# A change to a kernel

A Trainium2 kernel in raw Bass. Each change is traced through the code before it is run; then its result is given, and at the end why.

## The inputs

From the reference program:

~~~python
D_MODEL = 1024
BATCH = 1
SEQ = 256
DEPTH = 2
N_HEADS = 8
HEAD_DIM = 64
QK_WIDTH = 2 * N_HEADS * HEAD_DIM
V_WIDTH = N_HEADS * 2 * HEAD_DIM
Q_BLOCK = 128
ATTN_SCALE = HEAD_DIM ** -0.5
CONV_WIDTH = 31
D_FF = 3584
N_EXPERTS = 8
TOP_K = 2
PLE_DIM = 256
N_EVEN = (DEPTH + 1) // 2
N_ODD = DEPTH // 2
NORM_EPS = 1e-6
LN_EPS = 1e-5
kernel_name = 'hybrid_diffattn_conformer_moe_ple'
~~~

The reference program's inputs, by name, type and shape:

~~~text
x: float32 [1, 256, 1024]
p: float32 [2, 1, 256, 256]
mix_norm_g: float32 [2, 1024]
ffn_norm_g: float32 [2, 1024]
attn_w_qkv: float32 [1, 1024, 3072]
attn_w_o: float32 [1, 1024, 1024]
attn_g_q: float32 [1, 2, 64]
attn_g_k: float32 [1, 2, 64]
attn_lam_q1: float32 [1, 64]
attn_lam_k1: float32 [1, 64]
attn_lam_q2: float32 [1, 64]
attn_lam_k2: float32 [1, 64]
attn_g_sub: float32 [1, 128]
conv_w_pw1: float32 [1, 1024, 2048]
conv_b_pw1: float32 [1, 2048]
conv_w_dw: float32 [1, 31, 1024]
conv_b_dw: float32 [1, 1024]
conv_ln_g: float32 [1, 1024]
conv_ln_b: float32 [1, 1024]
conv_w_pw2: float32 [1, 1024, 1024]
conv_b_pw2: float32 [1, 1024]
ffn_w_gate: float32 [1, 1024, 3584]
ffn_w_up: float32 [1, 1024, 3584]
ffn_w_down: float32 [1, 3584, 1024]
moe_w_router: float32 [1, 1024, 8]
moe_b_router: float32 [1, 8]
moe_w_gate: float32 [1, 8, 1024, 3584]
moe_w_up: float32 [1, 8, 1024, 3584]
moe_w_down: float32 [1, 8, 3584, 1024]
ple_w_proj: float32 [2, 256, 1024]
ple_norm_g: float32 [2, 1024]
ple_gate_norm_g: float32 [2, 1024]
ple_w_gate: float32 [2, 1024, 1024]
~~~

## The kernel

This version passes the check below. Parts that the changes do not touch are left out, as marked.

~~~python
from contextlib import ExitStack
import concourse.bass as bass
from concourse import mybir
F32 = mybir.dt.float32
F32R = mybir.dt.float32r
I32 = mybir.dt.int32
ACT = mybir.ActivationFunctionType
ALU = mybir.AluOpType
AX = mybir.AxisListType.X
# ... lines 10 to 19 stand in the diff
            attn_lam_q1, attn_lam_k1, attn_lam_q2, attn_lam_k2, attn_g_sub,
            conv_w_pw1, conv_b_pw1, conv_w_dw, conv_b_dw, conv_ln_g, conv_ln_b,
            conv_w_pw2, conv_b_pw2, ffn_w_gate, ffn_w_up, ffn_w_down,
            moe_w_router, moe_b_router, moe_w_gate, moe_w_up, moe_w_down,
            ple_w_proj, ple_norm_g, ple_gate_norm_g, ple_w_gate, out):
    _, S, D = x.shape
    T = S // P
    KT = D // P
# ... lines 28 to 30 left out
    H = attn_w_o.shape[1] // P
    HD = P // 2
    TAPS = conv_w_dw.shape[1]
    NQKV = attn_w_qkv.shape[2] // CW
    NO = D // CW
# ... lines 36 to 39 left out
    EXTRA = P // 4
# ... lines 41 to 56 left out
    U_PW1 = U_GATE0 + 4 * NO
    U_PW2 = U_PW1 + 16
    U_MOE = U_PW2 + 4 * NO
# ... lines 60 to 65 left out
    with ExitStack() as ctx:
        def sb(name, shape, dt=F32, to=ctx):
            return to.enter_context(nc.sbuf_tensor(name, shape, dt))
        def sem(name):
            return ctx.enter_context(nc.semaphore(name))
        ring = sb("weight_ring", [P, RING, 2 * UNIT])
        whi = sb("weight_hi", [P, SPLIT, UNIT], F32R)
        wlo = sb("weight_lo", [P, SPLIT, UNIT], F32R)
        xres = sb("residual", [P, T, D])
        ident = sb("identity", [P, P])
        iota = sb("iota", [P, P])
        ones = sb("ones", [P, P])
        vecs = sb("column_vectors", [P, 96])
        small = sb("small", [P, 160])
        rbias = sb("router_bias", [P, NE])
        jpos = sb("job_positions", [P, T, NCOL])
        jgate = sb("job_gates", [P, T, NCOL])
        jtab = sb("job_table", [1, NCOL + 2], I32)
# ... lines 84 to 93 stand in the diff
        pnat1, = overlay(("p_rows_1", [P, T, 2 * P], F32))
        sb("late_region", [P, 2 * HW + KT * EXTRA + S])
        hhi, = overlay(("h_rows_hi", [P, T, D], F32R))
        xn = sb("normed", [P, T, D])
        ahi, alo = overlay(("act_hi", [P, KT, S], F32R), ("act_lo", [P, KT, S], F32R))
        prob, amix, amixT, ident_r, mask_r = overlay(("prob", [P, 3, 2, 3 * P], F32), ("mixed_prob", [P, 2, 3 * P], F32),
                                    ("mixed_prob_T", [P, 2, 3 * P], F32),
                                    ("identity_r", [P, P], F32R), ("mask_r", [P, P], F32R))
        xehi, xelo, hlo = overlay(("job_act_hi", [P, KT, P], F32R), ("job_act_lo", [P, KT, P], F32R),
                                  ("h_rows_lo", [P, T, D], F32R))
        sb("act_region", [P, 2 * KT * S])
        v_sb, qT, kT = overlay(("values", [P, T, D], F32), ("q_T", [P, H, S], F32),
                               ("k_T", [P, H, S], F32))
        sg, hid, hThi, hTlo, ysb, sel, selg, selT = overlay(
# ... lines 108 to 111 left out
        _, hTf, _, selgl, _, hidl, sell = overlay(
# ... lines 113 to 115 left out
            ("extra_hidden", [P, HW], F32), ("extra_one_hot", [P, T, EXTRA], F32R))
        _, scratch = overlay(("before_scratch", [P, 2 * T * CW], F32), ("table_scratch", [P, 2 * T * CW], F32))
        xe = sg[:, 1, :].rearrange("p (k n) -> p k n", k=KT)
# ... lines 119 to 135 stand in the diff
        ssq = small[:, 142:146]
        extra_pos = small[:, 146:148]
        hsq, hstd, hrstd = small[:, 8:24], small[:, 24:40], small[:, 40:56]
        neglam, lamsum, lamexp = small[:, 56:57], small[:, 57:59], small[:, 59:61]
        gsub = small[:, 61:62]
        mx, nmx = small[:, 64:68], small[:, 68:80]
        psum_e, pinv = small[:, 80:92], small[:, 92:96]
        logits = small[:, 96:112].rearrange("p (t e) -> p t e", t=T)
# ... lines 144 to 152 stand in the diff
        unit_used = sem("unit_used")
        consts_in = sem("consts_in")
        late_in = sem("late_in")
# ... lines 156 to 161 left out
        vecsT_ready = sem("vecsT_ready")
# ... lines 163 to 208 left out
        rdiag_done = sem("rdiag_done")
        rbc_ready = sem("rbc_ready")
        rbc_done = sem("rbc_done")
# ... lines 212 to 221 stand in the diff
        csq_done = sem("csq_done")
        var_ready = sem("var_ready")
        cstd_done = sem("cstd_done")
# ... lines 225 to 277 left out
            def to(self, n):
                while self.next < n:
                    self.one(self.next, self.j)
                    self.next += 1
        class Order:
            def __init__(self, eng, s):
                self.eng, self.s, self.n = eng, s, 0
            def add(self, ins):
                ins.then_inc(self.s, 1)
                self.n += 1
                return self.n
            def wait(self, n):
                self.eng.wait_ge(self.s, n)
            def step(self, ins):
                self.wait(self.add(ins))
# ... lines 293 to 296 left out
        def _(sp):
            def load(piece, src, j, kt=4):
                slot = piece % RING
                if piece >= RING:
                    sp.wait_ge(lo_done, after(2 * (piece - RING) + 2, JOB, j))
                dst = ring[:, slot, :].rearrange("p (t n) -> p t n", t=kt)
                sp.dma_start(dst, src).then_inc(piece_in[slot], 16)
# ... lines 304 to 307 left out
            def feed_forward(first, wg, wu, wd, j=None, proj=None):
                def rows(at, s):
# ... lines 310 to 312 left out
                at = first
                for s in range(STEPS):
                    columns(at, wg, s, j)
                    at += 2
                    if s:
                        rows(at, s - 1)
                        at += 2
                    columns(at, wu, s, j)
                    at += 2
                if proj is not None:
# ... lines 323 to 331 stand in the diff
                    for i in range(UNITS[s] // 2):
                        at = s * GW + i * 2 * P
                        load(first + DOWN[s] // 2 + i, wd[at:at + 2 * P, :].rearrange("(t p) n -> p t n", p=P), j, 2)
                for s in range(3):
                    wide(GATE[s], wg, s)
                    if s:
                        rows(s - 1)
                    wide(UP[s], wu, s)
                columns(first + GATE[3] // 2, wg, STEPS - 1, j)
                columns(first + UP[3] // 2, wu, STEPS - 1, j)
                rows(2)
# ... lines 343 to 351 stand in the diff
            for c in range(NO):
                columns((U_WO + 4 * c) // 2, wo, c)
            feed_forward(U_FFN // 2, ffn_w_gate[0], ffn_w_up[0], ffn_w_down[0],
# ... lines 355 to 357 left out
            for i, c in enumerate((0, 2, 1, 3)):
                columns((U_PW1 + 4 * i) // 2, wpw1, c)
# ... lines 360 to 362 left out
            sp.wait_ge(tab_done, 1)
            _, jobs = job_counts(sp)
            def weights_of(column):
                e = sp.snap(sp.value_load(jtab[0:1, column], min_val=0, max_val=NE - 1))
# ... lines 367 to 374 left out
            for c in range(NO):
                for t in range(T):
                    sp.wait_ge(out_ready, T * c + t + 1)
                    sp.dma_start(out[0, t * P:(t + 1) * P, c * CW:(c + 1) * CW],
                                 xres[:, t, c * CW:(c + 1) * CW]).then_inc(stored, 16)
            sp.wait_ge(stored, 16 * NO * T)
        @block.gpsimd
        def _(pool):
            pool.memset(ident[:, :], 0.0).then_inc(pool_seq, 1)
            pool.memset(mask[:, :], 0.0).then_inc(pool_seq, 1)
            pool.memset(ones[:, :], 1.0).then_inc(pool_seq, 1)
# ... lines 386 to 394 left out
            for i, src in enumerate((attn_lam_q1, attn_lam_k1, attn_lam_q2, attn_lam_k2)):
                pool.dma_start(lamv[:, i, :], src.broadcast_to([P, HD])).then_inc(late_in, 16)
            pool.dma_start(wr[:, :, :], moe_w_router[0].rearrange("(t p) e -> p t e", p=P)).then_inc(late_in, 16)
            pool.dma_start(rbias[:, :], moe_b_router.broadcast_to([P, NE])).then_inc(late_in, 16)
            def embedding_inputs(i):
# ... lines 400 to 402 left out
                pool.dma_start(gbc[:, :], ple_norm_g[i:i + 1, :].broadcast_to([P, D])).then_inc((p_in, g_in)[i], 16)
# ... lines 404 to 406 left out
            pool.dma_start(cT[:, 0:4, 0:2 * P], conv_b_pw2[0:1, :].rearrange("a (c n) -> a c n", c=4)
                           .broadcast_to([P, 4, 2 * P])).then_inc(b_in, 16)
            pool.wait_ge(alo_done, 24)
            pool.dma_start(ysb[:, :], ffn_norm_g[1:2, :].broadcast_to([P, D])).then_inc(g_in, 16)
# ... lines 411 to 413 left out
        def _(pe):
            def wait_unit(u, j):
                pe.wait_ge(lo_done, after(u + 1, JOB, j))
# ... lines 417 to 420 left out
            def linear_unit(u, i, banks, tiles, j=None, ah=ahi, al=alo):
                wait_unit(u, j)
                s = u % SPLIT
                for k in range(2):
                    kt = 2 * i + k
                    cols = slice(k * CW, (k + 1) * CW)
                    for t in range(tiles):
                        rows = slice(t * P, (t + 1) * P)
# ... lines 429 to 477 left out
            def feed_forward(u0, n0, j, job, side, gap=0):
# ... lines 479 to 501 left out
                side(STEPS)
                hidden_transpose(n0 + STEPS, T, job)
                side(STEPS + 1)
# ... lines 505 to 514 stand in the diff
                transpose_half(xn, half)
            for c in range(NQKV):
                if c >= 2:
                    pe.wait_ge(chunk_free, c - 1)
                for i in range(4):
# ... lines 520 to 522 left out
                    if i == 1 and 1 <= c <= 4:
# ... lines 524 to 526 left out
                        for t in range(T):
                            for h in range(4):
                                last = pe.transpose(ps[:, 4 + t, h * P:(h + 1) * P],
                                                    xn[:, t, h * P:(h + 1) * P], ident[:, :])
# ... lines 531 to 586 left out
            def p_project(u, j, i):
                pe.wait_ge(pTlo_done, i + 1)
                for k in range(2):
                    wait_unit(u + k, j)
                    s = (u + k) % SPLIT
                    for t in range(T):
                        if j is None and k == 0 and t == 1:
                            pe.wait_ge(hTlo_done, STEPS)
                        for half in range(2):
                            rows, cols = slice(t * P, (t + 1) * P), slice(half * CW, (half + 1) * CW)
# ... lines 597 to 620 left out
            for c in range(4):
                pe.wait_ge(chunk_free, C_PW1 + c - 1)
                for i in range(4):
# ... lines 624 to 627 left out
                    for k in range(2):
                        kt = 2 * i + k
                        for b in range(4):
                            cols = slice(k * CW + b * P, k * CW + (b + 1) * P)
# ... lines 632 to 638 left out
                if c == 0:
                    pe.wait_ge(rdiag_done, 1)
                    for t in range(T):
# ... lines 642 to 662 stand in the diff
                last = pe.matmul(ps[:, 3, 0:S], ones[:, :], csq[:, b, :], start=b == 0, stop=b == KT - 1)
            last.then_inc(var_ready, 1)
            linear(U_PW2, C_PW2, NO, 5, update=4)
            x_transpose(4, 1)
            for t in range(T):
                rows = slice(t * P, (t + 1) * P)
                for kt in range(KT):
                    pe.wait_ge(alo_done, 24 + kt // 2 + 1)
                    for a in (ahi, alo):
                        last = pe.matmul(ps[:, 0, 2 * t * NE:2 * (t + 1) * NE], a[:, kt, rows], wr2[:, kt, :],
                                         start=kt == 0 and a is ahi, stop=kt == KT - 1 and a is alo)
# ... lines 674 to 676 left out
            pe.matmul(ps[:, 1, 0:NE], upper[:, :], m[:, 0, :], start=True, stop=True)
# ... lines 678 to 707 left out
            def light_job(j):
                halves = [slice(half * LIGHT, (half + 1) * LIGHT) for half in range(2)]
                def step(n):
                    return after(GROUPS + n, GROUPS, j)
                def wait_raw(u):
                    slot = (u // 2) % RING
                    pe.wait_ge(piece_in[slot], after(16 * (u // 2 // RING + 1), 16 * (JOB // 2 // RING), j))
                def wide_unit(u, lhs, bank, first, last):
# ... lines 716 to 719 left out
                    ins.then_inc(lo_done, 1)
                def narrow_unit(u, i, bank):
# ... lines 722 to 727 left out
                    ins.then_inc(lo_done, 1)
# ... lines 729 to 768 left out
            def small_job(j):
                def step(n):
                    return after(GROUPS + n, GROUPS, j)
# ... lines 772 to 792 left out
                def small_down(s):
                    pe.wait_ge(ghTlo_done, step(s + 1))
                    for kt in range(UNITS[s]):
                        rows = slice(kt * P, (kt + 1) * P)
# ... lines 797 to 820 left out
            def big_job(j):
# ... lines 822 to 824 left out
                def wide_unit(unit, hi, lo, banks, first, last):
                    pe.wait_ge(big_lo_done, unit + 1)
# ... lines 827 to 831 left out
                def narrow_unit(unit, i, bank):
                    pe.wait_ge(big_lo_done, unit + 1)
# ... lines 834 to 839 left out
                def extra_linear(unit, s, i, at):
# ... lines 841 to 851 left out
                    ins.then_inc(lo_done, 1)
                def extra_down(unit, s, kt):
# ... lines 854 to 859 left out
                    ins.then_inc(lo_done, 1)
# ... lines 861 to 887 left out
                def down_section(s):
# ... lines 889 to 891 left out
                    def main(kt):
                        rows = slice(kt * P, (kt + 1) * P)
# ... lines 894 to 948 left out
                for half in range(2):
# ... lines 950 to 952 left out
                    for t in range(T):
                        rows, cols = slice(t * P, (t + 1) * P), slice(half * CW, (half + 1) * CW)
# ... lines 955 to 970 left out
        def _(act):
            def split_hi(u, j):
                act.wait_ge(piece_in[(u // 2) % RING],
# ... lines 974 to 976 left out
                act.activation(whi[:, u % SPLIT, :], raw(u), ACT.Copy).then_inc(hi_done, 1)
            split = Splitter(split_hi)
            own = Order(act, act_seq)
            rows = [(V_MIX, mix_norm_g, 16), (V_FFN, ffn_norm_g, 16), (V_PLEG, ple_gate_norm_g, 16),
                    (V_BPW1, conv_b_pw1, 16), (V_BDW, conv_b_dw, 8), (V_LNG, conv_ln_g, 8),
                    (V_LNB, conv_ln_b, 8)]
            for at, src, n in rows:
                act.dma_start(kT[at:at + n, 0, 0:P], src.rearrange("l (c n) -> (l c) n", n=P)
                              ).then_inc(consts_in, 16)
            for at, src in ((V_GQ, attn_g_q), (V_GK, attn_g_k)):
                act.dma_start(kT[at:at + 1, 0, 0:P], src.rearrange("l c n -> l (c n)")).then_inc(consts_in, 16)
            act.dma_start(kT[V_GSUB:V_GSUB + 1, 0, 0:P], attn_g_sub).then_inc(consts_in, 16)
# ... lines 989 to 993 left out
            def root(r):
                act.wait_ge(sum_done, r)
                act.activation(std, ssum, ACT.Sqrt, bias=eps, scale=1.0 / D).then_inc(std_done, 1)
# ... lines 997 to 1007 left out
            act.activation(xn[:, 0, :], xres[:, 0, :], ACT.Square, accum_out=ssum[:, 0:1]).then_inc(first_a, 1)
            act.wait_ge(first_a, 1)
            act.wait_ge(first_d, 1)
            act.activation(std, ssum, ACT.Sqrt, bias=eps, scale=1.0 / D).then_inc(first_std, 1)
# ... lines 1012 to 1014 left out
            def qk_transposed(c):
                act.wait_ge(qkT_ready, c + 1)
                dst, gain = (qT, V_GQ) if c < 2 else (kT, V_GK)
                for t in range(T):
                    ins = act.activation(dst[:, 4 * (c % 2):4 * (c % 2) + 4, t * P:(t + 1) * P],
                                         ps[:, 4 + t, :].rearrange("p (h n) -> p h n", h=4), ACT.Copy,
                                         scale=vecs[:, gain:gain + 1])
                ins.then_inc(qkT_done, 1)
            for c in range(NQKV):
                q = U_QKV + 4 * c + 3
                pair = ps[:, 2 * (c % 2):2 * (c % 2) + 2, :]
                if c < 4:
# ... lines 1027 to 1030 left out
                    act.activation(xn[:, :, CW:D], pair, ACT.Square).then_inc(qk_sq, 1)
                    act.wait_ge(qk_ssq, c + 1)
                    act.activation(hstd, hsq, ACT.Sqrt, bias=eps, scale=1.0 / HD).then_inc(qk_std, 1)
                    split.to(q + 6)
                    qk_transposed(c)
                else:
                    split.to(q + 4)
                    act.wait_ge(unit_used, q + 1)
                    act.activation(v_sb[:, :, (c - 4) * CW:(c - 3) * CW], pair, ACT.Copy).then_inc(v_done, 1)
            act.activation(ident_r[:, :], ident[:, :], ACT.Copy)
            act.activation(mask_r[:, :], mask[:, :], ACT.Copy).then_inc(mask_r_done, 1)
            act.wait_ge(late_in, 16 * N_LATE)
            act.activation(wr2[:, :, 0:NE], wr[:, :, :], ACT.Copy).then_inc(wr_done, 1)
            act.wait_ge(lam_part, 1)
            act.activation(lamexp, lamsum, ACT.Exp).then_inc(lam_part, 1)
            def exps(h):
# ... lines 1047 to 1049 left out
                for t in range(T):
                    for c in range(2):
                        i = 4 * (h % 3) + 2 * t + c
                        keys = slice(0, P) if t == 0 else slice(P, 3 * P)
                        ins = act.activation(prob[:, h % 3, c, keys], ps[:, 2 * (h % 2) + c, keys], ACT.Exp,
                                             scale=HD ** -0.5, bias=nmx[:, i:i + 1],
                                             accum_out=psum_e[:, i:i + 1])
                ins.then_inc(exp_done, 1)
            def head_out(h):
# ... lines 1059 to 1062 left out
                own.wait(n)
                act.activation(xn[:, :, h * P:(h + 1) * P],
                               ps[:, 6 + h % 2, 0:S].rearrange("p (t n) -> p t n", t=T),
                               ACT.Copy).then_inc(o_done, 1)
            split.to(U_WO + 4)
            exps(0)
            for h in range(H):
# ... lines 1070 to 1074 left out
                act.activation(amixT[:, h % 2, :], ps[:, 4 + h % 2, 0:3 * P], ACT.Copy).then_inc(amT_done, 1)
# ... lines 1076 to 1078 left out
            act.activation(hstd, hsq, ACT.Sqrt, bias=eps, scale=1.0 / P).then_inc(on_step, 1)
            for half in range(2):
                hi_half(4, half, lambda kt: gsub)
            def feed_forward(u0, n0, j, job):
                u = u0
                def hidden_hi(n):
                    act.wait_ge(hT_ready, after(n, STEPS, job))
                    act.activation(hThi[:, :, :], ps[:, 2:4, :], ACT.Copy).then_inc(hThi_done, 1)
# ... lines 1087 to 1113 left out
            act.activation(pThi[:, :, :], ps[:, 4, :].rearrange("p (k n) -> p k n", k=2),
                           ACT.Copy).then_inc(pThi_done, 1)
# ... lines 1116 to 1118 left out
            def embed_root(i, u_proj, j):
# ... lines 1120 to 1124 left out
                act.activation(hstd[:, 0:2], hsq[:, 0:2], ACT.Sqrt, bias=eps, scale=1.0 / D).then_inc(e_std, 1)
            def gate_sigmoid(i, c, q, j):
# ... lines 1127 to 1129 left out
                for t in range(T):
                    act.activation(sgm[:, t, :], ps[:, 4 + 2 * c + t, :], ACT.Sigmoid,
                                   scale=rstd[:, t:t + 1]).then_inc(sgm_done, 1)
# ... lines 1133 to 1160 left out
            act.activation(xn[:, 1, S:2 * S], ps[:, 4, 0:S], ACT.Copy).then_inc(rbc_done, 1)
            def sigmoids(cc):
                act.wait_ge(glu_in, cc + 1)
                for b in range(4):
                    ch = 4 * cc + b
# ... lines 1166 to 1194 stand in the diff
                act.wait_ge(cent_done, b + 1)
                act.activation(csq[:, 4 * b:4 * b + 4, :], cy[:, 4 * b:4 * b + 4, :],
                               ACT.Square).then_inc(csq_done, 1)
            act.wait_ge(var_ready, 1)
            act.activation(xn[:, 0, CW:CW + S], ps[:, 3, 0:S], ACT.Sqrt, bias=lneps,
                           scale=1.0 / D).then_inc(cstd_done, 1)
            for b in range(KT):
                act.wait_ge(cn_done, b // 2 + 1)
                act.activation(csq[:, b, :], cy[:, b, :], ACT.Silu, bias=vecs[:, V_LNB + b:V_LNB + b + 1],
                               scale=vecs[:, V_LNG + b:V_LNG + b + 1]).then_inc(cs_done, 1)
                if b % 2:
                    act.wait_ge(cs_done, b + 1)
                    act.activation(ahi[:, b - 1:b + 1, :], csq[:, b - 1:b + 1, :], ACT.Copy).then_inc(ahi_done, 1)
# ... lines 1208 to 1213 left out
            for t in range(T):
                act.wait_ge(hf_done, t + 1)
                act.activation(hhi[:, t, :], hrow[:, t, :], ACT.Copy).then_inc(hhi_done, 1)
            act.wait_ge(r_step, 1)
            act.activation(small[:, 140:142], small[:, 138:140], ACT.Exp).then_inc(r_step, 1)
            def gather_hi(n, j):
                for b in range(2):
                    act.wait_ge(xe_ready, after(n + b + 1, 2, j))
                    act.activation(xehi[:, 4 * b:4 * b + 4, :],
                                   ps[:, 6 + b, :].rearrange("p (k n) -> p k n", k=4),
                                   ACT.Copy).then_inc(xehi_done, 1)
            def gather_light(n, j, banks=(6, 7)):
                for b in range(2):
                    act.wait_ge(xe_ready, after(n + b + 1, 2, j))
                    act.activation(xe[:, 4 * b:4 * b + 4, :],
                                   ps[:, banks[b], :].rearrange("p (k n) -> p k n", k=4)[:, :, 0:LIGHT],
                                   ACT.Copy).then_inc(xe_done, 1)
# ... lines 1231 to 1233 left out
            def light_job(j):
                def step(n):
                    return after(GROUPS + n, GROUPS, j)
                def hidden_T(s):
                    act.wait_ge(ghT_ready, step(s + 1))
                    n = UNITS[s] // 2
                    act.activation(hTf[:, 0:n, :], ps[:, 2, 0:n * P].rearrange("p (f n) -> p f n", f=n),
                                   ACT.Copy).then_inc(ghThi_done, 1)
                act.sem_inc(hi_done, JOB)
                for s in range(GROUPS):
# ... lines 1244 to 1246 left out
                    act.wait_ge(lo_done, after(U_MOE + GATE[s] + UNITS[s], JOB, j))
                    act.wait_ge(gh_done, step(s))
                    act.activation(sg_row[:, 0:cols], ps[:, 0, 0:cols], ACT.Silu).then_inc(gsilu_done, 1)
                    if s == 1:
                        act.wait_ge(selT_ready, j + 1)
                        act.activation(selT[:, :], ps[:, 6, 0:S], ACT.Copy).then_inc(selT_done, 1)
# ... lines 1253 to 1256 left out
                act.wait_ge(lo_done, after(U_MOE + JOB, JOB, j))
                act.activation(ysb[:, 0:CW], ps[:, 3, :], ACT.Copy).then_inc(y_done, 2)
                split.to(U_MOE + 4)
            def small_job(j):
                def step(n):
                    return after(GROUPS + n, GROUPS, j)
                def small_hi(s):
                    act.wait_ge(ghT_ready, step(s + 1))
                    n = UNITS[s] // 4
                    act.activation(hThi[:, 0:n, :], ps[:, 2:2 + n, :], ACT.Copy).then_inc(ghThi_done, 1)
                split.j, split.next = j, U_MOE + 4
                for s in range(GROUPS):
# ... lines 1269 to 1276 left out
                    if s == 1:
                        split.to(U_MOE + UP[1] + 3)
                        act.wait_ge(selT_ready, j + 1)
                        act.activation(selT[:, :], ps[:, 6, 0:S], ACT.Copy).then_inc(selT_done, 1)
# ... lines 1281 to 1284 left out
                for half in range(2):
                    act.activation(ysb[:, half * CW:(half + 1) * CW], ps[:, 4 + half, :],
                                   ACT.Copy).then_inc(y_done, 1)
            def big_job(j):
# ... lines 1289 to 1291 left out
                def small_hi(s):
                    act.wait_ge(ghT_ready, GROUPS + seen + s + 1)
                    n = UNITS[s] // 4
                    act.activation(hThi[:, 0:n, :], ps[:, 2:2 + n, :], ACT.Copy).then_inc(ghThi_done, 1)
                def extra_T(s):
                    act.wait_ge(lhT_ready, s + 1)
                    n = UNITS[s] // NQ
                    act.activation(hTl[:, 0:n, :], ps[:, 3, 0:n * P].rearrange("p (f n) -> p f n", f=n),
                                   ACT.Copy).then_inc(lhT_done, 1)
                for s in range(GROUPS):
                    u, n = U_MOE + GATE[s], UNITS[s]
                    if s == 0:
                        split.to(u + 6)
                        act.wait_ge(xel_ready, 1)
                        act.activation(xel[:, :, :], ps[:, 7, 0:KT * EXTRA].rearrange("p (k n) -> p k n", k=KT),
                                       ACT.Copy).then_inc(xel_done, 1)
                        split.to(u + 8)
                        act.wait_ge(selTl_ready, 1)
                        act.activation(selT[:, :], ps[:, 2, 0:S], ACT.Copy).then_inc(selT_done, 1)
                        act.activation(selTl[:, :], ps[:, 3, 0:S], ACT.Copy).then_inc(selTl_done, 1)
# ... lines 1312 to 1320 left out
                    act.wait_ge(lo_done, base + GATE[s] + n)
# ... lines 1322 to 1332 left out
                for half in range(2):
                    act.activation(ysb[:, half * CW:(half + 1) * CW], ps[:, 4 + half, :],
                                   ACT.Copy).then_inc(y_done, 1)
# ... lines 1336 to 1345 left out
            act.activation(pThi[:, :, :], ps[:, 0, :].rearrange("p (k n) -> p k n", k=2),
                           ACT.Copy).then_inc(pThi_done, 1)
# ... lines 1348 to 1359 left out
        def _(dve):
            def split_lo(u, j):
                dve.wait_ge(hi_done, after(u + 1, JOB, j))
                dve.tensor_tensor(wlo[:, u % SPLIT, :], raw(u), whi[:, u % SPLIT, :].bitcast(F32),
                                  ALU.subtract).then_inc(lo_done, 1)
            split = Splitter(split_lo)
            own = Order(dve, dve_seq)
            def square_half(r, half):
                cols = slice(half * CW, (half + 1) * CW)
                dve.tensor_tensor_reduce(out=xn[:, 1, cols], in0=xres[:, 1, cols], in1=xres[:, 1, cols],
                                         scale=1.0, scalar=0.0, op0=ALU.mult, op1=ALU.add,
# ... lines 1371 to 1378 left out
            def lo_half(m, half, gain, banks=4):
                for b in range(2):
                    dve.wait_ge(ahi_done, 4 * m + 2 * half + b + 1)
                    for k in range(2):
                        kt = 4 * half + 2 * b + k
                        src = ps[:, banks + 2 * half + b, k * S:(k + 1) * S]
                        if gain is None:
                            ins = dve.tensor_tensor(alo[:, kt, :], src, ahi[:, kt, :].bitcast(F32), ALU.subtract)
                        else:
                            ins = dve.scalar_tensor_tensor(alo[:, kt, :], src, gain(kt),
                                                           ahi[:, kt, :].bitcast(F32), ALU.mult, ALU.subtract)
                    ins.then_inc(alo_done, 1)
            def add_half(half, q, banks, r):
                dve.wait_ge(unit_used, q + 1)
                cols = xres[:, :, half * CW:(half + 1) * CW]
                dve.tensor_tensor(cols, cols, ps[:, banks:banks + 2, :], ALU.add).then_inc(x_half, 1)
# ... lines 1395 to 1400 stand in the diff
            dve.tensor_tensor_reduce(out=xn[:, 1, :], in0=xres[:, 1, :], in1=xres[:, 1, :], scale=1.0,
                                     scalar=0.0, op0=ALU.mult, op1=ALU.add,
                                     accum_out=ssum[:, 1:2]).then_inc(first_d, 1)
            dve.wait_ge(first_std, 1)
            own.step(dve.reciprocal(rstd, std))
            for t in range(T):
                dve.tensor_scalar(xn[:, t, :], xres[:, t, :], rstd[:, t:t + 1], None,
# ... lines 1408 to 1415 stand in the diff
                lo_half(0, half, vec(V_MIX))
            dve.wait_ge(late_in, 16 * N_LATE)
            own.step(dve.tensor_tensor(lamv[:, 0:4:2, :], lamv[:, 0:4:2, :], lamv[:, 1:4:2, :], ALU.mult))
            dve.reduce_sum(lamsum, lamv[:, 0:4:2, :], AX).then_inc(lam_part, 1)
            for c in range(NQKV):
# ... lines 1421 to 1423 left out
                if c < 4:
# ... lines 1425 to 1427 left out
                    dve.tensor_reduce(h16, xn[:, :, CW:D].rearrange(groups, n=HD), AX,
# ... lines 1429 to 1444 left out
            def maxima(h):
# ... lines 1446 to 1452 left out
                dve.tensor_scalar(nmx[:, 4 * b:4 * b + 4], mx, -HD ** -0.5, None, ALU.mult).then_inc(max_done, 1)
# ... lines 1454 to 1460 left out
            for h in range(H):
# ... lines 1462 to 1473 left out
                own.wait(n)
# ... lines 1475 to 1544 left out
            def embed_norm(i):
# ... lines 1546 to 1553 left out
                own.wait(n)
                dve.sem_inc(e_done, 1)
            def gated_add(i, c, r):
# ... lines 1557 to 1567 left out
                if not i:
                    own.wait(n)
# ... lines 1570 to 1597 left out
            root(3)
            for t in range(T):
                n = own.add(dve.tensor_scalar(xn[:, 0, S + t * P:S + (t + 1) * P], ident[:, :], rstd[:, t:t + 1],
# ... lines 1601 to 1606 stand in the diff
                rbc = xn[:, 1:2, S:2 * S].broadcast_to([P, 4, S])
                dve.tensor_tensor(csq[:, 0:4, :], ps[:, 2:4, :].rearrange("p b (a n) -> p (b a) n", n=S), rbc,
                                  ALU.mult).then_inc(glu_in, 1)
                own.step(dve.tensor_tensor(csq[:, 4:8, :], ps[:, 0:2, :].rearrange("p b (a n) -> p (b a) n", n=S),
                                           rbc, ALU.mult))
                dve.wait_ge(glu_in, cc + 1)
                dve.sem_inc(chunk_free, 2)
            def glu(cc):
                dve.wait_ge(glu_sig, cc + 1)
                for b in range(4):
                    ch = 4 * cc + b
                    n = own.add(dve.scalar_tensor_tensor(
                        cT[:, ch, TAPS - 1:TAPS - 1 + S], csq[:, 4 + b, :],
                        vecs[:, V_BPW1 + ch:V_BPW1 + ch + 1], csq[:, b, :], ALU.add, ALU.mult))
                own.wait(n)
                dve.sem_inc(glu_done, 1)
            split.to(U_PW1 + 7 + 4)
# ... lines 1624 to 1647 stand in the diff
                                  xn[:, 0:1, 0:S].broadcast_to([P, 4, S]), ALU.subtract).then_inc(cent_done, 1)
            dve.wait_ge(cstd_done, 1)
            own.step(dve.reciprocal(xn[:, 1, 0:S], xn[:, 0, CW:CW + S]))
            for b in range(4):
                dve.tensor_tensor(cy[:, 2 * b:2 * b + 2, :], cy[:, 2 * b:2 * b + 2, :],
                                  xn[:, 1:2, 0:S].broadcast_to([P, 2, S]), ALU.mult).then_inc(cn_done, 1)
            for b in range(4):
                dve.wait_ge(ahi_done, 20 + b + 1)
                dve.tensor_tensor(alo[:, 2 * b:2 * b + 2, :], csq[:, 2 * b:2 * b + 2, :],
                                  ahi[:, 2 * b:2 * b + 2, :].bitcast(F32), ALU.subtract).then_inc(alo_done, 1)
            dve.wait_ge(b_in, 16)
            for t in range(T):
                row4 = xres[:, t, :].rearrange("p (a n) -> p a n", a=4)
                n = own.add(dve.tensor_tensor(row4, row4, cT[:, 0:4, 0:2 * P], ALU.add))
            own.wait(n)
# ... lines 1663 to 1688 left out
            for part in range(2):
# ... lines 1690 to 1694 left out
                own.wait(n)
# ... lines 1696 to 1765 left out
            own.wait(n)
# ... lines 1767 to 1778 left out
            own.wait(n)
# ... lines 1780 to 1792 left out
            own.wait(n)
# ... lines 1794 to 1798 left out
            own.wait(n)
# ... lines 1800 to 1804 left out
            own.wait(n)
# ... lines 1806 to 1810 left out
            own.wait(n)
# ... lines 1812 to 1814 left out
            own.wait(n)
# ... lines 1816 to 1835 left out
            def light_job(j, following):
                def step(n):
                    return after(GROUPS + n, GROUPS, j)
                dve.sem_inc(ghTlo_done, GROUPS)
                for s in range(GROUPS):
                    cols = UNITS[s] * HW // 4
                    dve.wait_ge(gsilu_done, step(s + 1))
                    dve.wait_ge(lo_done, after(U_MOE + UP[s] + UNITS[s], JOB, j))
# ... lines 1844 to 1849 left out
                dve.wait_ge(lo_done, after(U_MOE + JOB, JOB, j))
            def small_job(j):
                def step(n):
                    return after(GROUPS + n, GROUPS, j)
# ... lines 1854 to 1883 left out
            def big_job(j):
# ... lines 1885 to 1888 left out
                def hidden(s):
# ... lines 1890 to 1895 left out
                    dve.wait_ge(lo_done, base + UP[s] + UNITS[s])
# ... lines 1897 to 1927 left out
                dve.wait_ge(lo_done, base + JOB)
                for q in range(NQ):
                    rows = slice(q * EXTRA, (q + 1) * EXTRA)
# ... lines 1931 to 1933 left out
            def first_following():
# ... lines 1935 to 1939 left out
                own.wait(n)
# ... lines 1941 to 1989 left out
~~~

## The check

Each version is built for the chip and then run in the instruction-level simulator with its race detector on. The run must end, and the outputs must be finite and agree with the reference within bounds. A version can fail by a data race, a semaphore race, a deadlock, NaN or inf, wrong values, a read of memory that it has not written, or a refusal by the build. The simulator fills memory that was never written with NaN and refuses most reads of bytes that still belong to an earlier tile.

## Change 1, to the kernel above

~~~diff
--- before.py
+++ after.py
@@ -10,10 +10,10 @@
 P = 128
 CW = 512
 UNIT = 2 * CW
-N_CONSTS = 12
+N_CONSTS = 18
 N_LATE = 6
-PE_BLOCKS = [0, 1, 2, 3]
-DVE_BLOCKS = [4, 5, 6, 7]
+TAPG = 8
+CG = 32
 RING = 14
 SPLIT = 4
 def program(nc, x, p, mix_norm_g, ffn_norm_g, attn_w_qkv, attn_w_o, attn_g_q, attn_g_k,
@@ -84,10 +84,10 @@
         def overlay(*specs):
             with ExitStack() as phase:
                 return [sb(name, shape, dt, phase) for name, shape, dt in specs]
-        taps, mask, upper, wr, wr2, lamv = overlay(
-            ("conv_taps", [P, TAPS * KT], F32), ("causal_mask", [P, P], F32), ("strict_upper", [P, P], F32),
+        taps, mask, upper, wr, wr2, lamv, ident4 = overlay(
+            ("conv_taps", [P, KT * TAPG * 4], F32), ("causal_mask", [P, P], F32), ("strict_upper", [P, P], F32),
             ("router_raw", [P, KT, NE], F32), ("router_hi_lo", [P, KT, 2 * NE], F32R),
-            ("lambda_vectors", [P, 4, HD], F32))
+            ("lambda_vectors", [P, 4, HD], F32), ("stacked_identity", [P, CG], F32))
         xel, sgl, hTl, selTl = overlay(
             ("extra_act", [P, KT, EXTRA], F32), ("extra_silu", [P, HW], F32), ("extra_hidden_T", [P, 2, P], F32),
             ("extra_one_hot_T", [P, S], F32))
@@ -119,17 +119,23 @@
         row_of = lambda v: v[:, :, :].rearrange("p t n -> p (t n)")
         sg_row, hid_row, hThi_row, hTlo_row = row_of(sg), row_of(hid), row_of(hThi), row_of(hTlo)
         hrow, = overlay(("h_rows", [P, T, D], F32))
-        cT, cy, csq = overlay(("conv_in_T", [P, KT, TAPS - 1 + S], F32), ("conv_out_T", [P, KT, S], F32),
+        cT, cy, csq = overlay(("conv_in_T", [P, KT, TAPS + S], F32), ("conv_out_T", [P, KT, S], F32),
                               ("conv_square", [P, KT, S], F32))
         emb, _, sgm, gbc, pThi, pTlo = overlay(
             ("embedding", [P, T, D], F32), ("beside_hidden_T", [P, D], F32), ("gate_sigmoid", [P, T, CW], F32),
             ("norm_row", [P, D], F32), ("p_T_hi", [P, 2, S], F32R), ("p_T_lo", [P, 2, S], F32R))
         _, pnat = overlay(("before_p_rows", [P, 5 * D], F32), ("p_rows", [P, T, 2 * P], F32))
-        sb("stage_region", [P, KT * (TAPS - 1 + S) + 2 * KT * S])
-        NDIAG = 8
-        def diag(n):
-            at = CW + n % 4 * P
-            return xn[:, n % NDIAG // 4, at:at + P]
+        sb("stage_region", [P, KT * (TAPS + S) + 2 * KT * S])
+        X4_PIECE = U_MOE // 2 + 2
+        X4W = 4 * (TAPG - 1) + S
+        X4_SLOT = X4_PIECE % RING
+        assert X4_SLOT + 7 <= RING
+        shared = ring[:, X4_SLOT:X4_SLOT + 7, :].rearrange("p s n -> p (s n)")
+        x4 = shared[:, 0:KT * 4 * X4W].rearrange("p (b g n) -> p b g n", b=KT, g=4)
+        W4_AT = KT * 4 * X4W
+        def w4(b):
+            at = W4_AT + b % 4 * TAPG * P
+            return shared[:, at:at + TAPG * P].rearrange("p (k n) -> p k n", k=TAPG)
         ps = ctx.enter_context(nc.psum_tensor("psum", [P, 8, CW], F32))
         eps, lneps = small[:, 0:1], small[:, 1:2]
         ssum, std, rstd = small[:, 2:4], small[:, 4:6], small[:, 6:8]
@@ -144,9 +150,8 @@
         V_MIX, V_FFN, V_PLEG, V_BPW1, V_BDW, V_LNG, V_LNB, V_GQ, V_GK, V_GSUB = \
             0, 16, 32, 48, 64, 72, 80, 88, 89, 90
         NV = 91
-        TAPROWS = TAPS * KT // 2
         stage_v = kT[0:NV, 0, 0:P]
-        stage_t = [kT[0:TAPROWS, 1, 0:P], kT[0:TAPROWS, 2, 0:P]]
+        stage_t = [kT[:, 1, 0:P], kT[:, 2, 0:P]]
         piece_in = [sem(f"piece_in{i}") for i in range(RING)]
         hi_done = sem("hi_done")
         lo_done = sem("lo_done")
@@ -212,10 +217,11 @@
         glu_in = sem("glu_in")
         glu_sig = sem("glu_sig")
         glu_done = sem("glu_done")
-        diag_done = sem("diag_done")
-        diag_used = sem("diag_used")
+        tap_pad_done = sem("tap_pad_done")
+        x4_in = sem("shifted_in")
+        w4_done = sem("tap_weights_done")
+        conv4_used = sem("conv_block_done")
         convp_done = sem("convp_done")
-        conv_done = sem("conv_done")
         mean_ready = sem("mean_ready")
         mean_done = sem("mean_done")
         cent_done = sem("centred_done")
@@ -323,9 +329,21 @@
                     load(at, proj.rearrange("(t p) n -> p t n", p=P), None, 2)
                     at += 1
                 rows(at, STEPS - 1)
+            def shifted_copies():
+                for cc in range(2):
+                    sp.wait_ge(lo_done, U_PW1 + 6 + 4 * cc)
+                    sp.wait_ge(glu_done, cc + 1)
+                    for g in range(4):
+                        for c in range(4):
+                            n = min(X4W, TAPS + S - c)
+                            sp.dma_start(x4[c * CG:(c + 1) * CG, 4 * cc:4 * cc + 4, g, 0:n],
+                                         cT[g * CG:(g + 1) * CG, 4 * cc:4 * cc + 4, c:c + n]).then_inc(x4_in, 16)
+                sp.wait_ge(conv4_used, KT)
             def expert(first, wg, wu, wd, j=None):
                 def wide(unit, w, s):
                     for i in range(4):
+                        if j is None and unit == 0 and i == X4_PIECE - U_MOE // 2:
+                            shifted_copies()
                         load(first + unit // 2 + i, w[i * 2 * P:(i + 1) * 2 * P, s * GW:(s + 1) * GW]
                              .rearrange("(t p) n -> p t n", p=P), j, 2)
                 def rows(s):
@@ -343,9 +361,12 @@
                 rows(3)
             for t in range(T):
                 sp.dma_start(xres[:, t, :], x[0, t * P:(t + 1) * P, :]).then_inc(x_in, 16)
-            tap_rows = conv_w_dw[0].rearrange("k (c n) -> (k c) n", n=P)
-            for i in range(2):
-                sp.dma_start(stage_t[i], tap_rows[i * TAPROWS:(i + 1) * TAPROWS, :]).then_inc(consts_in, 16)
+            for k in range(TAPG):
+                n = min(4, TAPS - 4 * k)
+                at = k % 4 * CG
+                sp.dma_start(stage_t[k // 4][at:at + CG, 0:n * CG].rearrange("b (c n) -> b c n", n=CG),
+                             conv_w_dw[0, 4 * k:4 * k + n, :].rearrange("c (b n) -> b c n", n=CG)
+                             ).then_inc(consts_in, 16)
             sp.wait_ge(consts_in, 16 * N_CONSTS)
             for c in range(NQKV):
                 columns((U_QKV + 4 * c) // 2, wqkv, c)
@@ -505,10 +526,10 @@
                 down(u + gap, n0 + STEPS, STEPS - 1, T, j, job, side)
             pe.wait_ge(consts_in, 16 * N_CONSTS)
             pe.wait_ge(masks_done, 4)
+            pe.wait_ge(tap_pad_done, 1)
             pe.transpose(ps[:, 0, 0:NV], stage_v, ident[0:NV, 0:NV])
-            pe.transpose(ps[:, 0, P:P + TAPROWS], stage_t[0], ident[0:TAPROWS, 0:TAPROWS])
-            pe.transpose(ps[:, 0, 2 * P:2 * P + TAPROWS], stage_t[1],
-                         ident[0:TAPROWS, 0:TAPROWS]).then_inc(vecsT_ready, 1)
+            pe.transpose(ps[:, 0, P:2 * P], stage_t[0], ident[:, :])
+            pe.transpose(ps[:, 0, 2 * P:3 * P], stage_t[1], ident[:, :]).then_inc(vecsT_ready, 1)
             pe.wait_ge(vecs_done, 1)
             pe.wait_ge(xn_done, 2)
             for half in range(2):
@@ -642,21 +663,21 @@
                         last = pe.matmul(ps[:, 4, t * P:(t + 1) * P], ones[:, :],
                                          xn[:, 0, S + t * P:S + (t + 1) * P], start=True, stop=True)
                     last.then_inc(rbc_ready, 1)
-            n = 0
-            pe.wait_ge(glu_done, 1)
-            for ch in PE_BLOCKS:
-                for k in range(TAPS):
-                    pe.wait_ge(diag_done, n + 1)
-                    pe.matmul(ps[:, 4 + ch, 0:S], diag(n), cT[:, ch, k:k + S],
-                              start=k == 0, stop=k == TAPS - 1).then_inc(diag_used, 1)
-                    n += 1
+            for ch in range(KT):
+                pe.wait_ge(x4_in, 16 * 16 * (ch // 4 + 1))
+                pe.wait_ge(w4_done, ch + 1)
+                if ch >= 4:
+                    pe.wait_ge(convp_done, ch - 3)
+                for k in range(TAPG):
+                    for g in range(4):
+                        rows = slice(g * CG, (g + 1) * CG)
+                        last = pe.matmul(ps[rows, 4 + ch % 4, 0:S], w4(ch)[:, k, rows],
+                                         x4[:, ch, g, 4 * k:4 * k + S], start=k == 0, stop=k == TAPG - 1)
+                last.then_inc(conv4_used, 1)
             pe.wait_ge(glu_done, 2)
-            for n, ch in enumerate(PE_BLOCKS + DVE_BLOCKS):
-                if ch in PE_BLOCKS:
-                    pe.wait_ge(convp_done, PE_BLOCKS.index(ch) + 1)
-                else:
-                    pe.wait_ge(conv_done, DVE_BLOCKS.index(ch) + 1)
-                last = pe.matmul(ps[:, 0, 0:S], ones[:, :], cy[:, ch, :], start=n == 0, stop=n == KT - 1)
+            for ch in range(KT):
+                pe.wait_ge(convp_done, ch + 1)
+                last = pe.matmul(ps[:, 0, 0:S], ones[:, :], cy[:, ch, :], start=ch == 0, stop=ch == KT - 1)
             last.then_inc(mean_ready, 1)
             for b in range(KT):
                 pe.wait_ge(csq_done, b // 4 + 1)
@@ -1166,29 +1187,17 @@
                     ins = act.activation(csq[:, b, :], csq[:, b, :], ACT.Sigmoid,
                                          bias=vecs[:, V_BPW1 + KT + ch:V_BPW1 + KT + ch + 1])
                 ins.then_inc(glu_sig, 1)
-            def diagonals(first, n):
-                for m in range(first, n):
-                    i, k = m // TAPS, m % TAPS
-                    if m >= NDIAG:
-                        act.wait_ge(diag_used, m - NDIAG + 1)
-                    at = k * KT + PE_BLOCKS[i]
-                    act.activation(diag(m), ident[:, :], ACT.Copy, scale=taps[:, at:at + 1]).then_inc(diag_done, 1)
-                    if i and k == 4:
-                        conv_out(i - 1)
-            def conv_out(i):
-                ch = PE_BLOCKS[i]
-                act.wait_ge(diag_used, TAPS * (i + 1))
-                act.activation(cy[:, ch, :], ps[:, 4 + ch, 0:S], ACT.Identity,
+            def conv_out(ch):
+                act.wait_ge(conv4_used, ch + 1)
+                act.activation(cy[:, ch, :], ps[:, 4 + ch % 4, 0:S], ACT.Identity,
                                bias=vecs[:, V_BDW + ch:V_BDW + ch + 1]).then_inc(convp_done, 1)
             split.to(U_PW1 + 7 + 4)
             sigmoids(0)
-            diagonals(0, NDIAG)
             split.to(U_PW1 + 15 + 4)
-            diagonals(NDIAG, NDIAG + 4)
             sigmoids(1)
             split.to(U_PW2 + 4)
-            diagonals(NDIAG + 4, TAPS * len(PE_BLOCKS))
-            conv_out(len(PE_BLOCKS) - 1)
+            for ch in range(KT):
+                conv_out(ch)
             act.wait_ge(mean_ready, 1)
             act.activation(xn[:, 0, 0:S], ps[:, 0, 0:S], ACT.Copy, scale=1.0 / D).then_inc(mean_done, 1)
             for b in range(2):
@@ -1395,6 +1404,7 @@
                 dve.wait_ge(x_half, 2 * (r - 1) + half + 1)
             def vec(at):
                 return lambda kt: vecs[:, at + kt:at + kt + 1]
+            dve.memset(stage_t[1][P - CG:P, TAPS % 4 * CG:P], 0.0).then_inc(tap_pad_done, 1)
             dve.memset(eps, EPS)
             own.step(dve.memset(lneps, LN_EPS))
             dve.wait_ge(x_in, 16 * T)
@@ -1408,8 +1418,9 @@
                                   ALU.mult).then_inc(xn_done, 1)
             dve.wait_ge(vecsT_ready, 1)
             dve.tensor_copy(vecs[:, 0:NV], ps[:, 0, 0:NV])
-            own.step(dve.tensor_copy(taps[:, :].rearrange("p (a n) -> p a n", a=2),
-                                     ps[:, 0, P:3 * P].rearrange("p (a n) -> p a n", a=2)[:, :, 0:TAPROWS]))
+            dve.tensor_copy(taps[:, :].rearrange("p (b k g) -> p k b g", k=TAPG, g=4),
+                            ps[:, 0, P:3 * P].rearrange("p (k b g) -> p k b g", k=TAPG, g=4))
+            own.step(dve.reduce_sum(ident4[:, :], ident[:, :].rearrange("p (c n) -> p n c", n=CG), AX))
             own.step(dve.tensor_scalar(gsub, vecs[:, V_GSUB:V_GSUB + 1], 1.0 - LAM0, None, ALU.mult))
             dve.sem_inc(vecs_done, 1)
             for half in range(2):
@@ -1601,6 +1612,7 @@
                                               None, ALU.mult))
             own.wait(n)
             dve.sem_inc(rdiag_done, 1)
+            dve.memset(cT[:, :, TAPS - 1 + S:TAPS + S], 0.0)
             own.step(dve.memset(cT[:, :, 0:TAPS - 1], 0.0))
             def glu_scale(cc):
                 dve.wait_ge(unit_used, U_PW1 + 8 * cc + 8)
@@ -1624,24 +1636,23 @@
             dve.wait_ge(rbc_done, 1)
             glu_scale(0)
             glu(0)
+            def tap_weights(b):
+                if b >= 4:
+                    dve.wait_ge(conv4_used, b - 3)
+                dve.tensor_tensor(w4(b).rearrange("p k (g n) -> p (k g) n", n=CG),
+                                  ident4[:, :].unsqueeze(1).broadcast_to([P, 4 * TAPG, CG]),
+                                  taps[:, b * 4 * TAPG:(b + 1) * 4 * TAPG].unsqueeze(2)
+                                  .broadcast_to([P, 4 * TAPG, CG]), ALU.mult).then_inc(w4_done, 1)
+            for b in range(4):
+                split.to(U_PW1 + 13 + 2 * b)
+                dve.wait_ge(lo_done, U_PW1 + 10 + 2 * ((b + 1) // 2))
+                tap_weights(b)
             split.to(U_PW1 + 15 + 4)
             glu_scale(1)
             split.to(U_PW2 + 4)
             glu(1)
-            last_of = {}
-            for k in range(TAPS):
-                for ch in DVE_BLOCKS:
-                    src, w = cT[:, ch, k:k + S], taps[:, k * KT + ch:k * KT + ch + 1]
-                    if k == 0:
-                        last_of[ch] = own.add(dve.tensor_scalar(
-                            cy[:, ch, :], src, w, vecs[:, V_BDW + ch:V_BDW + ch + 1], ALU.mult, ALU.add))
-                        continue
-                    own.wait(last_of[ch])
-                    ins = dve.scalar_tensor_tensor(cy[:, ch, :], src, w, cy[:, ch, :], ALU.mult, ALU.add)
-                    if k < TAPS - 1:
-                        last_of[ch] = own.add(ins)
-                    else:
-                        ins.then_inc(conv_done, 1)
+            for b in range(4, KT):
+                tap_weights(b)
             dve.wait_ge(mean_done, 1)
             for b in range(2):
                 dve.tensor_tensor(cy[:, 4 * b:4 * b + 4, :], cy[:, 4 * b:4 * b + 4, :],
~~~

### Trace

1. Hunks in order.
- Constants: `N_CONSTS` 12→18; `PE_BLOCKS`/`DVE_BLOCKS` give way to `TAPG=8`, `CG=32`.
- Late overlay: `taps` 248→256 columns, new `ident4` [P,32].
- `cT` gains one column per block; `x4` and `w4` are views of seven `ring` slots.
- `stage_t` is now full [P,128].
- Semaphores: `tap_pad_done`, `x4_in`, `w4_done`, `conv4_used` replace `diag_*`/`conv_done`.
- SP: `shifted_copies` and eight tap loads.
- PE: full transposes; convolution of all eight blocks in banks 4–7.
- ACT: `diagonals` removed; `conv_out` for all blocks.
- DVE: pad memset, new `taps` layout, `ident4`, `cT` tail memset, `tap_weights`; vector convolution removed.

2. Constants count. ACT issues 7 row loads, 2 gains and 1 `attn_g_sub`, 10 in all; SP issues `for k in range(TAPG)`, 8. The total of 18 matches `N_CONSTS`, and every printed wait takes the full total.

3. Is all of `stage_t` written? Piece k fills rows `k % 4 * CG` and `n*CG` columns. k=0 fills rows 0–31, columns 0–127; k=4 starts the second tile; k=7 has n=3, so rows 96–127, columns 0–95. `dve.memset(stage_t[1][P - CG:P, TAPS % 4 * CG:P], 0.0)` writes columns 96–127 there, and PE waits `tap_pad_done`. No gap remains.

4. Layout. The staged value at row (k%4)*32+block, column c*32+n is tap 4k+c of channel block*32+n. Transposed, it stands on partition c*32+n at free index k*32+b*4+g, exactly what `"p (k b g) -> p k b g"` reads. `ident4` reduces over c and gives 1 where n equals the column. `ident` is ordered through `masks_done`, PE and `vecsT_ready`. The first late overlay totals 256+128+128+64+128+256+32 = 992 columns. `pnat1`'s 512 columns end exactly at the end of `upper`, which the later router uses. The pool wait before the `pnat1` load is left out.

5. Arithmetic. Output row g*32+m sums `w4` on partition c*32+m (tap 4k+c) times `x4[.., g, 4k+s]`, which is `cT[g*32+m, b, 4k+s+c]`. The top index is 28+255+3 = 286, the new column, zeroed by `dve.memset(cT[:, :, TAPS - 1 + S:TAPS + S], 0.0)`. X4W is 284 and n is min(284, 287-c) = 284 for every c, so `x4` is fully written. The values are right.

6. Is the PSUM use legal? Four column tiles write one bank at partitions 0, 32, 64 and 96. The Trainium skill's PSUM page says `first_mm` clears bank × written quadrants, so each g's `start=k == 0` touches its own group only. Bank 4's earlier use ends with `rbc_done`, which precedes glu. For ch=4, `convp_done >= 1` frees bank 4; for ch=7, `convp_done >= 4` frees bank 7. This closes.

7. Ring slots. Only differences from U_PW1 matter: PW1 is 16 units, PW2 8, so U_MOE = U_PW1+24, and `X4_PIECE` minus 14 is piece U_PW1/2+0. The seven slots therefore held PW1 units 0–13, two per slot. (The assert's slot number depends on unseen lines.) `x4` cc=0 covers columns 0–4543, the first three slots, units 0–5; it waits `lo_done >= U_PW1+6`. cc=1 covers 4544–9087, slots up to the fifth, units to 9; it waits +10. `w4` for b=0 is 9088–10111 (+10), b=1 reaches the sixth slot (+12), b=2 (+12), b=3 12160–13183 (+14). All match, within 14336 columns.

8. Could SP stall everything? PW2 pieces and the first two expert pieces precede `shifted_copies`; the call to `expert` with j None is in left-out lines. DVE's `split.to(U_PW1 + 19)` at b=3 needs ACT's hi of unit 18, issued before `sigmoids(1)`, and PE's unit 14. PE gets chunks 2 and 3 because `glu_scale(0)` adds 2 to `chunk_free` first. For b=4, `conv4_used >= 1` needs only ch 0. SP's closing `sp.wait_ge(conv4_used, KT)` protects the reload of the slots. No cycle appears.

9. Removed waits. `diag_used` and `conv_done` guarded `xn` and `cy`; DVE's centring still waits `mean_done`, after PE has waited all eight `convp_done`. `cT` is now read only by DMAs, finished before the last blocks' matmuls. The chain holds.

10. What do the `x4_in` increments count? Each cc issues 4×4 = 16 DMAs of +16: 256, then 512. PE's first wait is `pe.wait_ge(x4_in, 16 * 16 * (ch // 4 + 1))`: 256 for ch 0–3, 512 for ch 4–7. Must the first 256 come from cc=0? SP's cc=1 group waits `lo_done >= U_PW1+10` and `glu_done >= 2`. `glu_done` 2 comes from DVE's `glu(1)`, behind `glu_sig`, `glu_in` and PE's `unit_used` U_PW1+16. None of these waits on `x4_in`, and PE's own wait on 256 stands after PW1 with nothing signalled back to SP before `conv4_used`. The cc=1 DMAs may thus be in flight while a cc=0 DMA is unfinished.

11. Does one issuing queue order them? The DMA page of the Trainium skill says completion is not FIFO per issuing engine, and that two DMAs in flight on one semaphore let a wait pass before the earlier has landed. Here engine shares from cc=1 can supply part of 256, so ch 0 could read unlanded `x4`. In time cc=0 has a head start of a whole glu phase, so the numbers would probably come out right; the ordering is still missing. Printed counterparts differ: `piece_in` is per slot with reuse behind `lo_done`, and `consts_in`, `late_in` and `stored` are awaited at totals. The 512 wait is a total and is sound.

12. Weighing. Layout, arithmetic, slot release, banks and progress close on printed lines. Space grows by 32 bytes. What remains is the intermediate wait on `x4_in` at 256, which increments of either group can meet on the code as written. The forecast is a semaphore race at that wait; doubt remains over whether the detector treats one queue's DMAs as ordered.

Verdict before the run: it fails with a semaphore race (chance of passing: 30 in 100).

### Result

The version failed with a semaphore race.

~~~text
SemaphoreRace: SP (I-223) increments semaphore 179:shifted_in from 256 to 272 and is not ordered after PE (I-3320)'s wait for it >= 256, which can be met by SP (I-205) (incremented it to 16), SP (I-206) (incremented it to 32), SP (I-207) (incremented it to 48), SP (I-208) (incremented it to 64), SP (I-209) (incremented it to 80), SP (I-210) (incremented it to 96), SP (I-211) (incremented it to 112), SP (I-212) (incremented it to 128), SP (I-213) (incremented it to 144), SP (I-214) (incremented it to 160), SP (I-215) (incremented it to 176), SP (I-216) (incremented it to 192), SP (I-217) (incremented it to 208), SP (I-218) (incremented it to 224), SP (I-219) (incremented it to 240), SP (I-220) (incremented it to 256) and also by SP (I-206) (incremented it to 32), SP (I-207) (incremented it to 48), SP (I-208) (incremented it to 64), SP (I-209) (incremented it to 80), SP (I-210) (incremente
~~~

## Trying a fix

Steps 10 and 11 found it. SP I-205 to I-220 are the sixteen `cc=0` copies, up to 256 on `shifted_in`; I-223 is the first `cc=1` copy. PE's wait for 256 (I-3320) needs that group ordered after the counted increments; SP supplies this by waiting first.

~~~diff
--- before.py
+++ after.py
@@ -334,4 +334,6 @@
                     sp.wait_ge(lo_done, U_PW1 + 6 + 4 * cc)
                     sp.wait_ge(glu_done, cc + 1)
+                    if cc:
+                        sp.wait_ge(x4_in, 16 * 16 * cc)
                     for g in range(4):
                         for c in range(4):
~~~

All `cc=1` increments now come after the full 256, so PE's first wait can be met only by `cc=0`; the 512 wait is the total. The `cc=0` copies depend on nothing later in SP's stream, so the added wait closes no cycle, and no space or count changes. The remaining risk is a second fault in ring reuse or left-out lines that the first message hid. Chance of passing: 84 in 100.

The patched version passed the check.

The run confirms that with `sp.wait_ge(x4_in, 16 * 16 * cc)` the count is accepted and that no second fault hid behind it; the patched version was not run on a chip. The patch cures the fault and gives up one overlap: copies of `cc` = 1 can no longer be in flight beside those of `cc` = 0. The try names only one of two sound orders; placing the second group after PE's wait would also serve.

## Why change 1 failed

The message names an increment from `cc` = 1 beside PE's wait for 256. Among equal DMA increments on one semaphore, as here, an increment that a wait for a subtotal did not count is safe only when it is ordered after that wait or after the increments that the wait counted. By the Trainium skill's DMA page, issue from one engine does not order the completions, so it gives neither.

Before the change no DMA copied `cT` for the convolution: PE read `cT` itself behind `glu_done`, and its intermediate waits on `diag_done` counted increments of one engine, ACT, whose queue is in order.

A chip is exposed too: that page reports stale data from such sharing on trn2. How often here, given the gap between groups, is not run.

The trace in hindsight. The forecast was right. Step 10 decided it, and step 11 supplied the completion rule.

Step 9 is false in "`cT` is now read only by DMAs": DVE later reads it in `dve.tensor_tensor(row4, row4, cT[:, 0:4, 0:2 * P], ALU.add)`, after a reload awaited by `b_in`.

The result settles step 12's doubt: one issuing queue does not order these increments for the checker. The need for PE's unit 14 in step 8 and the `pnat1` load in step 4 rested on left-out lines. No second fault was named, and the patched version showed none.

To carry over. When a change makes two groups of DMAs count on one semaphore and waits for the first group's subtotal, check that the second group's issue is ordered after that wait or after the first group's landing; otherwise only the full total proves anything.
